# A change to a kernel

A Trainium2 kernel in Tile. Each change is traced through the code before it is run; then its result is given, and at the end why.

## The inputs

From the reference program:

~~~python
D_MODEL = 2048
BATCH = 1
SEQ = 512
DEPTH = 2
GRID_W = 64
CTX_LEN = 256
N_EVEN = (DEPTH + 1) // 2
N_ODD = DEPTH // 2
EPS = 1e-6
ROPE_THETA = 10000.0
ROPE_DIM = 64
QBLOCK = 128
POOL_WINDOWS = (2, 4, 8, 16)
POOL_GROUPS = 4
POOL_W = D_MODEL // 4
POOL_GC = POOL_W // POOL_GROUPS
MLA_HEADS = 12
MLA_NOPE = 128
MLA_VDIM = 128
MLA_QK = MLA_NOPE + ROPE_DIM
MLA_W = MLA_HEADS * MLA_VDIM
Q_RANK = D_MODEL // 4
KV_RANK = D_MODEL // 4
M_HEADS = 4
M_DQK = 128
M_DV = 256
M_QK_W = M_HEADS * M_DQK
M_V_W = M_HEADS * M_DV
M_CHUNK = 64
A_HEADS = 16
A_KV_HEADS = 2
A_HD = 64
A_GROUP = A_HEADS // A_KV_HEADS
A_W = A_HEADS * A_HD
A_KV_W = A_KV_HEADS * A_HD
WINDOW = 128
EV_SIZES = (POOL_W, POOL_W, Q_RANK, KV_RANK, ROPE_DIM, MLA_W)
EV_IN = POOL_W + POOL_W + Q_RANK + KV_RANK + ROPE_DIM + MLA_W
OD_SIZES = (M_QK_W, M_QK_W, M_V_W, M_V_W, 4 * M_HEADS, M_V_W, A_W, A_KV_W, A_KV_W, A_W)
OD_IN = 2 * M_QK_W + 3 * M_V_W + 4 * M_HEADS + 2 * A_W + 2 * A_KV_W
def setup_inputs(seed: int = 0) -> dict:
    key = jax.random.key(seed)
    ks = jax.random.split(key, 24)
    nrm = lambda k, shape, s: jax.random.normal(k, shape, F32) * s
    gain = lambda k, shape: 1.0 + 0.02 * jax.random.normal(k, shape, F32)
    f_bias = jnp.linspace(3.0, 6.0, M_HEADS, dtype=F32)
    gate_off = jnp.concatenate([jnp.zeros((M_HEADS,), F32), f_bias, jnp.zeros((M_HEADS,), F32), f_bias])
    return {
        'x': nrm(ks[0], (BATCH, SEQ, D_MODEL), 1.0),
        'c': nrm(ks[1], (BATCH, D_MODEL), 1.0),
        'ctx': nrm(ks[2], (BATCH, CTX_LEN, D_MODEL), 1.0),
        'c_ctx': nrm(ks[3], (D_MODEL,), 1.0),
        'ada_w': nrm(ks[4], (DEPTH, D_MODEL, 3 * D_MODEL), 0.5 * D_MODEL ** -0.5),
        'ada_b': nrm(ks[5], (DEPTH, 3 * D_MODEL), 0.02),
        'norm_w': gain(ks[6], (DEPTH, D_MODEL)),
        'ev_w_in': nrm(ks[7], (N_EVEN, D_MODEL, EV_IN), D_MODEL ** -0.5),
        'ev_q_norm': gain(ks[8], (N_EVEN, Q_RANK)),
        'ev_kv_norm': gain(ks[9], (N_EVEN, KV_RANK)),
        'ev_w_uq': nrm(ks[10], (N_EVEN, Q_RANK, MLA_HEADS * MLA_QK), Q_RANK ** -0.5),
        'ev_w_ukv': nrm(ks[11], (N_EVEN, KV_RANK, MLA_HEADS * (MLA_NOPE + MLA_VDIM)), KV_RANK ** -0.5),
        'ev_w_pool': nrm(ks[12], (N_EVEN, POOL_GROUPS, POOL_GC, POOL_GC), POOL_GC ** -0.5),
        'ev_pool_scale': gain(ks[13], (N_EVEN, POOL_W)),
        'ev_w_out': nrm(ks[14], (N_EVEN, EV_OUT, D_MODEL), EV_OUT ** -0.5),
        'od_w_in': nrm(ks[15], (N_ODD, D_MODEL, OD_IN), D_MODEL ** -0.5),
        'od_gate_b': gate_off + nrm(ks[16], (N_ODD, 4 * M_HEADS), 0.1),
        'od_head_norm': gain(ks[17], (N_ODD, M_V_W)),
        'od_sink': nrm(ks[18], (N_ODD, A_HEADS), 0.5),
        'od_w_out': nrm(ks[19], (N_ODD, OD_OUT, D_MODEL), OD_OUT ** -0.5),
        'final_norm': gain(ks[20], (D_MODEL,)),
    }
def setup_inputs(seed=0):
    import zlib
    import numpy as np
    out = dict(_drawn_inputs(seed))
    spreads = {}
    factors = {'ada_b': 4.112,
     'norm_w': 8.0,
     'ev_q_norm': 8.0,
     'ev_kv_norm': 8.0,
     'ev_w_uq': 4.655,
     'ev_pool_scale': 8.0,
     'od_head_norm': 8.0,
     'od_sink': 8.0,
     'final_norm': 2.873}
    for name, (base, spread) in spreads.items():
        noise = np.random.default_rng([zlib.crc32(name.encode()), seed]).standard_normal(out[name].shape)
        drawn = base * np.exp(spread * noise) if base else spread * noise
        out[name] = jnp.asarray(drawn.astype(out[name].dtype))
    for name, factor in factors.items():
        out[name] = (out[name] * factor).astype(out[name].dtype)
    return out
~~~

## The kernel

This version passes the check below. Parts that the changes do not touch are left out, as marked.

~~~python
import math
from contextlib import ExitStack
import concourse.bass as bass
import concourse.tile as tile
from concourse import mybir
from concourse._compat import with_exitstack
F32 = mybir.dt.float32
F32R = mybir.dt.float32r
AF = mybir.ActivationFunctionType
ALU = mybir.AluOpType
AX = mybir.AxisListType
PSUM = bass.MemoryType.PSUM
DRAM = bass.MemoryType.DRAM
P = 128
NX = 512
NC = 256
NT = 768
D = 2048
KC = 16
# ... lines 20 to 26 left out
C_ID, C_ONE, C_SEL, C_FOLD, C_N = 0, 128, 256, 258, 290
# ... lines 28 to 30 left out
def tile_hybrid_dit(ctx: ExitStack, tc: tile.TileContext, ts: dict, out: bass.AP, dbg=None, upto=99):
    nc = tc.nc
    T, V, S, G, DM = nc.tensor, nc.vector, nc.scalar, nc.gpsimd, nc.sync
# ... lines 34 to 40 left out
        def tile(self, shape, dt, name, tag, bufs=None):
            if tag == "pm" and "pm" not in self.bufs:
                if not self.one:
                    self.turn ^= 1
                tag = f"pm{self.turn}"
            return self.pool.tile(shape, dt, name=name, tag=tag, bufs=self.bufs[tag])
# ... lines 47 to 51 left out
        def tile(self, shape, dt, name, tag):
            return self.pool.tile(shape, dt, name=name, tag=tag, bufs=self.bufs)
    dpool = ctx.enter_context(tc.tile_pool(name="dscr", bufs=1, space=DRAM))
    cqd = [dpool.tile([P, NT], F32, name=f"cqd{i}") for i in range(4)]
    agd = [dpool.tile([P, NT], F32, name=f"agd{i}") for i in range(12)]
    zd = [dpool.tile([P, NT], F32, name=f"zd{i}") for i in range(16)]
    x1d = [dpool.tile([P, NX], F32, name=f"x1d{i}") for i in range(16)]
    akd = [dpool.tile([P, NT], F32, name=f"akd{i}") for i in range(2)]
# ... lines 60 to 64 left out
    st = cst.tile([P, KC, 32], F32, name="st")
    cc = cst.tile([P, 32], F32, name="cc")
    DM.dma_start(cc, ts["cc"])
    V.memset(st, 0.0)
    S.activation(st[:, :, 0], cc[:, 0:16], AF.Silu)
    S.activation(st[:, :, 1], cc[:, 16:32], AF.Silu)
    vec = cst.tile([P, V_N], F32, name="vec")
    DM.dma_start(vec, ts["vec"])
    con = cst.tile([P, C_N], F32, name="con")
    DM.dma_start(con, ts["con"])
# ... lines 75 to 77 left out
    fold = con[:, C_FOLD : C_FOLD + 32]
    av = [None] * 24
    wp = opool(ctx, "wp")
    tiny = opool(ctx, "tiny")
# ... lines 82 to 84 left out
    def load_w(src, n=1024, w=256, low=V):
        raw = wp.tile([P, 1024], F32, name="wraw", tag="wraw", bufs=3)
        DM.dma_start(raw[:, :n], src)
# ... lines 88 to 90 left out
            wh = wp.tile([P, 512], F32R, name="wh", tag="wh", bufs=4)
# ... lines 92 to 95 left out
    def ada_place(u, pb, n):
        a = cst.tile([P, 4, 2], F32, name=f"av{u}")
        for b4 in range(4):
            sl = slice(32 * b4, 32 * b4 + 32)
            ab = vec[sl, V_AB + 8 * u : V_AB + 8 * u + 8].rearrange("p (b v) -> p b v", v=2)
            V.tensor_tensor(a[sl, :, :n], pb[:, :n, b4::4].rearrange("p v b -> p b v"), ab[:, :, :n], op=ALU.add)
        av[u] = a
    def ada_steps(u, pp, tp, nb=3, nt=2):
        pa = pp.tile([P, 512], F32, name=f"pa{u}", tag="pm")
        for q in range(4):
            at = []
            for i in range(2):
                at.append(tp.tile([P, 2, 512], F32, name=f"at{u}_{q}_{i}", tag="ada", bufs=nb))
                DM.dma_start(at[i], ts["ada"][u, 2 * q + i].rearrange("p (k w) -> p k w", w=512))
            for qd in range(4):
                T.matmul(pa[32 * qd : 32 * qd + 32, :], st[:, 4 * q + qd, :], at[qd // 2][:, qd % 2, :],
                         start=q == 0, stop=q == 3, skip_group_check=True)
            if q == 3:
                tr = tp.tile([P, 16, 32], F32, name=f"ga{u}", tag="ga", bufs=1)
                V.transpose(tr.rearrange("p b r -> p (b r)"), pa)
                yield
                pb = pp.tile([32, 2, 16], F32, name=f"pb{u}", tag="pm")
# ... lines 118 to 123 stand in the diff
        for kc in range(16):
            at = tp.tile([P, 512], F32, name=f"at{u}_{kc}", tag="ada", bufs=nb)
# ... lines 126 to 138 stand in the diff
            tr = tp.tile([P, 512], F32, name="atr", tag=ttag, bufs=tbufs)
            V.transpose(tr, acc[v])
            V.tensor_reduce(red[:, v, :], tr.rearrange("p (b r) -> p b r", r=32), axis=AX.X, op=ALU.add)
            yield
        def finish():
            n = len(acc)
            pb = pp.tile([32, 2, 16], F32, name=f"pb{u}", tag="pm")
            T.matmul(pb[:, :n, :], fold, red[:, :n, :], start=True, stop=True)
            ada_place(u, pb, n)
        return finish
    class Background:
        def __init__(self, units, *args):
            self.it = self.steps(units, args)
        def steps(self, units, args):
            done = None
            for u in units:
                it = ada_vec_steps(u, *args)
                n = 0
                while True:
                    try:
                        next(it)
                    except StopIteration as e:
                        done = e.value
                        break
                    n += 1
                    if n == 16 and done:
                        done()
                    yield
            done()
        def step(self, n=1):
            for _ in range(n):
                next(self.it, None)
        def finish(self):
            for _ in self.it:
                pass
    def rstd_col(ps6, nb, mul=None, bufs=2):
        v1 = tiny.tile([P, 6], F32, name="rs1", tag="rs1", bufs=2)
        V.tensor_scalar(v1[:, :nb], ps6, EPS, None, op0=ALU.add)
        v2 = tiny.tile([P, 6], F32, name="rs2", tag="rs2", bufs=2)
        S.activation(v2[:, :nb], v1[:, :nb], AF.Sqrt)
        v3 = tiny.tile([P, 6], F32, name="rs3", tag="rs3", bufs=2)
        V.reciprocal(v3[:, :nb], v2[:, :nb])
        if mul is not None:
            v4 = tiny.tile([P, 6], F32, name="rs4", tag="rs4", bufs=2)
            V.tensor_scalar(v4[:, :nb], v3[:, :nb], mul, None, op0=ALU.mult)
            v3 = v4
        return v3
    def rows(v3, nb, pp, rb):
        for b0 in range(0, nb, 4):
            n = min(4, nb - b0)
            pb = pp.tile([P, 512], F32, name="prs", tag="pm")
            for b in range(n):
                dg = tiny.tile([P, P], F32, name="dg", tag="dg", bufs=2)
                V.tensor_scalar(dg, ident, v3[:, b0 + b : b0 + b + 1], None, op0=ALU.mult)
                T.matmul(pb[:, b * P : (b + 1) * P], ones, dg, start=b == 0, stop=b == n - 1, skip_group_check=True)
            V.tensor_copy(rb[:, b0 * P : (b0 + n) * P], pb[:, : n * P])
        return rb
    def stat_mm(ps6, sq, nb, d, first=True, last=True):
        col = onesd[d]
        for b in range(nb):
            T.matmul(ps6[:, b : b + 1], sq[:, b * P : (b + 1) * P], col,
                     start=first and b == 0, stop=last and b == nb - 1, skip_group_check=True)
# ... lines 201 to 206 left out
    def h_chunk(j, xt, rb, u0, layer, hh, hl, tp, vs=(0, 1), low=V):
# ... lines 208 to 213 left out
        t = tp.tile([P, PARTS[vs[-1]].stop - n0], F32, name="ht", tag="ht")
# ... lines 215 to 224 left out
    def tmode(px, pc, w, kcs, Hx, Hc, first, last):
        nb = len(px) if px is not None else len(pc)
        for i, kc in enumerate(kcs):
# ... lines 228 to 237 left out
        for i, kc in enumerate(kcs):
# ... lines 239 to 255 left out
        G.tensor_tensor(t2, sw, rope[1], op=ALU.mult)
        V.tensor_tensor(r[:, :NX], t1, t2, op=ALU.add)
    def rtmp(pool, bufs=1):
# ... lines 259 to 262 left out
    def h0_half(name):
        hp = opool(es0, name, side="right")
        for j in range(len(H0), len(H0) + 8):
            H0.append((hp.tile([P, NT], F32R, name=f"h0h{j}"), hp.tile([P, NT], F32R, name=f"h0l{j}")))
    h0_half("hp0")
    pp = ppool(esP, "ppA", px=4, pc=2, pm0=1, pm1=1)
    def new_px(n=1):
        return [pp.tile([P, 512], F32, name="px", tag="px", bufs=4) for _ in range(n)]
    def new_pc():
        return pp.tile([P, 2, 256], F32, name="pc", tag="pc", bufs=2)
# ... lines 273 to 305 left out
    for _ in range(FIRST):
        next(first_unit)
    rb0 = rows(r6, 6, pp, ssq0)
    for _ in first_unit:
# ... lines 310 to 312 left out
    pp.one = True
# ... lines 314 to 322 left out
    with tc.manual_schedule(engines={mybir.EngineType.PE}):
        ht = Ring(sp, 2)
# ... lines 325 to 354 left out
    KH = cp.tile([P, NT], F32R, name="KH")
    KL = cp.tile([P, NT], F32R, name="KL")
    ckv = [(cp.tile([P, NT], F32R, name=f"ckvh{j}"), cp.tile([P, NT], F32R, name=f"ckvl{j}")) for j in range(4)]
    esA = ExitStack()
    ap_ = opool(esA, "phA")
    OX, OC, NP = 8, 8 + NX + 8, 8 + NX + 8 + NC + 8
    def ta(name, n=NT):
        return ap_.tile([P, NP], F32, name=name, tag="ta", bufs=6)[:, :n]
    def c_evac(pairs, ssq):
        res = []
        for px, pc in pairs:
# ... lines 366 to 376 left out
    def c_norm(raw, v3, dst, vcol, tmp, pq, low=V):
# ... lines 378 to 384 left out
    pc = new_pc()
# ... lines 386 to 393 left out
    pp.one = False
    S.copy(kr[:, NX:], pc[:, 0, :])
    split(kr, KH, KL)
    bg = Background(range(8, 14), pp, ap_, 4, "ta", 6)
    def in_group(g, between=(), steps=(1, 1)):
        px, pc = new_px(2), new_pc()
        for kq in range(4):
            w = load_w(win[g, kq])
            bg.step(steps[0])
            tmode(px, [pc[:, b, :] for b in range(2)], w, range(4 * kq, 4 * kq + 4), HX0, HC0, kq == 0, kq == 3)
            bg.step(steps[1])
            if kq < len(between):
                between[kq]()
        return px, pc
    ssq = [ap_.tile([P, NT], F32, name="ssqc", tag="ssqc", bufs=1), 0]
    for g in range(2):
        px, pc = in_group(2 + g, steps=(2, 2))
        for b, r in enumerate(c_evac([(px[b], pc[:, b, :]) for b in range(2)], ssq)):
            G.dma_start(cqd[2 * g + b], r)
    p6 = pp.tile([P, 6], F32, name="cps6", tag="pm")
# ... lines 414 to 417 left out
    def pool_mean(g, px, pc):
        u = ta("pu", NP)
        G.memset(u, 0.0)
        S.copy(u[:, OX : OX + NX], px)
        S.copy(u[:, OC : OC + NC], pc)
        tab = ta("ptab", NP)
        G.dma_start(tab, ts["ptab"][g])
# ... lines 425 to 427 left out
        while n < wdw:
            nxt = ta("psm", NP)
            V.tensor_tensor(nxt[:, : NP - 2 * n + 1], s_[:, : NP - 2 * n + 1], s_[:, n : NP - n + 1], op=ALU.add)
# ... lines 431 to 433 left out
        dd = ta("pdd", NP)
        V.tensor_tensor(dd[:, OX : OX + m], s_[:, OX - hw : OX - hw + m], tab[:, OX : OX + m], op=ALU.mult)
        V.tensor_tensor(dd[:, OX : OX + m], dd[:, OX : OX + m], u[:, OX : OX + m], op=ALU.subtract)
        dh = ap_.tile([P, NP], F32R, name="pdh", tag="pdh", bufs=1)
        dl = ap_.tile([P, NP], F32R, name="pdl", tag="pdl", bufs=1)
        split(dd[:, OX : OX + m], dh[:, OX : OX + m], dl[:, OX : OX + m])
        return dh, dl
    def pool_mix(g, d):
        wpr = ta("wpr", P)
        G.dma_start(wpr, ts["w_pool"][:, g * P : (g + 1) * P])
        wpool = ap_.tile([P, P], F32R, name="wpoolh", tag="wpoolh")
        wpooll = ap_.tile([P, P], F32R, name="wpooll", tag="wpooll")
        split(wpr, wpool, wpooll)
        z = ta("pz")
        for sl, zs_ in ((slice(OX, OX + NX), slice(0, NX)), (slice(OC, OC + NC), slice(NX, NT))):
            qx = pp.tile([P, 512], F32, name="ppx", tag="pm")
            nn = zs_.stop - zs_.start
            for n, (w_, r_) in enumerate(((wpool, d[0]), (wpool, d[1]), (wpooll, d[0]))):
# ... lines 452 to 454 left out
    for pr in range(2):
        px, pc = in_group(4 + 2 * pr, steps=(1, 0))
        ds, zs = [], []
        def mean(b):
            ds.append(pool_mean(2 * pr + b, px[b], pc[:, b, :]))
        def mix(b):
            zs.append(pool_mix(2 * pr + b, ds[b]))
        mean(0)
        qx, qc = in_group(5 + 2 * pr, (lambda: mean(1), lambda: mix(0), lambda: None, lambda: mix(1)), (0, 0))
        for b in range(2):
            t = ta("psg")
            S.activation(t[:, :NX], qx[b], AF.Silu)
            S.activation(t[:, NX:], qc[:, b, :], AF.Silu)
# ... lines 468 to 474 stand in the diff
            S.activation(t[:, NX:], pc[:, b, :], AF.Silu)
            G.dma_start(agd[2 * i + b], t)
    bg.finish()
    esA.close()
    es0.close()
    esP.close()
    esP = ExitStack()
    pp = ppool(esP, "ppM", s2=2, pj=2, pm=2)
    def new_s2():
        return pp.tile([P, 1024], F32, name="s2", tag="s2")
    def new_pj():
        return pp.tile([P, 512], F32, name="pj", tag="pj")
    def new_pm(name="pm"):
        return pp.tile([P, 512], F32, name=name, tag="pm", bufs=2)
# ... lines 489 to 492 left out
    cq = [(cqp.tile([P, NT], F32R, name=f"cqh{j}"), cqp.tile([P, NT], F32R, name=f"cql{j}")) for j in range(4)]
    def tf(name, n=NT):
        return mp.tile([P, NT], F32, name=name, tag="tf", bufs=11)[:, :n]
    raw = []
    for j in range(4):
        raw.append(tf("cqr"))
        DM.dma_start(raw[j], cqd[j])
    c_norm(raw, rq, cq, V_QN, tf, pp, G)
    heads = [dict() for _ in range(12)]
    def tproj(w, src, evac):
        for sl in PARTS:
            t = new_pj()[:, : sl.stop - sl.start]
            for kc in range(4):
                W, L = w[kc]
                h, l = src[kc]
                for n, (w_, r_) in enumerate(((W, h), (W, l), (L, h))):
                    T.matmul(t, w_, r_[:, sl], start=kc == 0 and n == 0, stop=kc == 3 and n == 2)
                    yield sl.stop - sl.start
            with tc.high_priority():
                evac(t, sl)
    def p_nope(head, key):
        w = load_w(ts["ukk" if key == "k" else "uqn"][head], 512, P)
        h = mp.tile([P, NT], F32R, name=f"{key}nh", tag=f"{key}nh", bufs=3)
        l = mp.tile([P, NT], F32R, name=f"{key}nl", tag=f"{key}nl", bufs=3)
        heads[head][key] = (h, l)
        yield from tproj(w, ckv if key == "k" else cq, lambda t, sl: split(t, h[:, sl], l[:, sl]))
    def p_v(p):
        w = load_w(ts["ukv"][p])
        for b0 in (0, 2, 4):
            t = new_pj()
            for kc in range(4):
                for b in range(2):
                    ch, cl = (ckv[kc][i][:, (b0 + b) * P : (b0 + b + 1) * P] for i in range(2))
                    for n, (h_, w_) in enumerate(((ch, w[kc][0]), (ch, w[kc][1]), (cl, w[kc][0]))):
                        T.matmul(t[:, b * 256 : (b + 1) * 256], h_, w_,
                                 start=kc == 0 and n == 0 and b == 0, stop=kc == 3 and n == 2, skip_group_check=True)
                        yield 256
            if b0 == 0:
# ... lines 531 to 533 left out
            for a in range(2):
                vh, vl = heads[2 * p + a]["v"]
                with tc.high_priority():
                    split(tv[:, :, a * P : (a + 1) * P], vh[:, b0 : b0 + 2, :], vl[:, b0 : b0 + 2, :])
    def p_rope(p):
        w = load_w(ts["uqr"][p], 512, P)
# ... lines 540 to 544 left out
                S.copy(rr[:, sl], t)
        yield from tproj(w, cq, evac)
        for a in range(2):
            own, oth = slice(64 * a, 64 * a + 64), slice(64 - 64 * a, 128 - 64 * a)
            q = mp.tile([P, NT], F32R, name="qs", tag="qs", bufs=4)
            S.copy(q[own, :], rr[own, :])
            V.tensor_tensor(q[oth, :], rr[own, :], q[own, :], op=ALU.subtract)
            heads[2 * p + a]["qs"] = q
    def s_stage(un, qi):
        head, u = un
        H = heads[head]
# ... lines 556 to 565 stand in the diff
                T.matmul(s[:, c0 - k0 : c1 - k0], l_, r_[:, c0:c1], start=n == 0, stop=n == 4)
        s = s[:, :nk]
        nm = tiny.tile([P, 1], F32, name="nm", tag="nm", bufs=4)
        pr = tf("pr")
        sm = tiny.tile([P, 1], F32, name="sm", tag="sm", bufs=4)
        rs = tiny.tile([P, 1], F32, name="rs", tag="rs", bufs=4)
        with tc.high_priority():
            V.tensor_reduce(nm, s, axis=AX.X, op=ALU.max, negate=True)
            S.activation(pr[:, :nk], s, AF.Exp, bias=nm, scale=1.0, accum_out=sm)
            V.reciprocal(rs, sm)
            V.tensor_scalar(pr[:, :nk], pr[:, :nk], rs, None, op0=ALU.mult)
        H[(u, qi)] = pr
    def t_stage(un, qi):
        head, u = un
        H = heads[head]
# ... lines 581 to 585 left out
        for b0 in range(0, nk, 4):
            n = min(4, nk - b0)
            tp = new_pm("tp")
            for b in range(n):
                T.transpose(tp[:, b * P : (b + 1) * P], pr[:, (b0 + b) * P : (b0 + b + 1) * P], ident)
            tv = tp[:, : n * P].rearrange("p (b q) -> p b q", q=P)
            with tc.high_priority():
                split(tv, pth[:, b0 : b0 + n, qi * P : (qi + 1) * P], ptl[:, b0 : b0 + n, qi * P : (qi + 1) * P])
    def o_stage(un):
        head, u = un
        H = heads[head]
# ... lines 597 to 599 left out
        if u == 0:
            H["g"] = tf("gt")
            DM.dma_start(H["g"], agd[head])
            H["z"] = tf("zt")
        o = new_pm("om")
        for b in range(nk):
            for n, (v_, p_) in enumerate(((vh, pth), (vh, ptl), (vl, pth))):
                T.matmul(o[:, :256], v_[:, 6 - nk + b, :], p_[:, b, :],
                         start=b == 0 and n == 0, stop=b == nk - 1 and n == 2)
        sl = slice(u * 256, (u + 1) * 256)
        V.tensor_tensor(H["z"][:, sl], o[:, :256], H["g"][:, sl], op=ALU.mult)
        if u == 2:
            G.dma_start(zd[4 + head], H["z"])
    def projections():
        yield from p_v(0)
        yield from p_nope(0, "k")
        yield from p_nope(1, "k")
        yield from p_rope(0)
        yield from p_nope(0, "q")
        yield from p_nope(1, "q")
        for p in range(1, 6):
            yield from p_nope(2 * p, "k")
            yield from p_nope(2 * p, "q")
            yield from p_rope(p)
            yield from p_v(p)
            yield from p_nope(2 * p + 1, "k")
            yield from p_nope(2 * p + 1, "q")
# ... lines 627 to 629 left out
        raw = wp.tile([P, 1024], F32, name="wraw", tag="wraw", bufs=3)
# ... lines 631 to 633 left out
    def zx_pool(name, js):
        zxp = opool(ezx, name, side="right")
        for j in js:
            ZX.append((zxp.tile([P, NX], F32R, name=f"zxh{j}"), zxp.tile([P, NX], F32R, name=f"zxl{j}")))
# ... lines 638 to 655 left out
        p0.extend(new_pj() for _ in range(2))
# ... lines 657 to 675 left out
    with tc.manual_schedule(engines={mybir.EngineType.PE}):
# ... lines 677 to 681 left out
        for i, un in enumerate(units):
# ... lines 683 to 694 left out
    if upto <= 0:
        for j in range(16):
            t = wp.tile([P, NT], F32, name="dbgt", tag="wraw", bufs=3)
            DM.dma_start(t, zd[j])
            DM.dma_start(dbg["z"][j], t)
# ... lines 700 to 702 left out
    x1 = [x1p.tile([P, NT], F32, name=f"x1_{j}") for j in range(KC)]
    ssq1 = [x1p.tile([P, n], F32, name=f"ssq1_{v}") for v, n in enumerate((NX, NC))]
# ... lines 705 to 707 left out
    tz = opool(etz, "tz")
    ZC = [(zcp.tile([P, NC], F32R, name=f"zch{j}"), zcp.tile([P, NC], F32R, name=f"zcl{j}")) for j in range(KC)]
    begun = set()
    def out0_evac(g, vs, px, pc):
        for b in range(2):
            j = 2 * g + b
            xr = tz.tile([P, NT], F32, name="xr", tag="ht", bufs=3)
            sq = tz.tile([P, NT], F32, name="sq1", tag="ht", bufs=3)
            sl = slice(PARTS[vs[0]].start, PARTS[vs[-1]].stop)
            DM.dma_start(xr[:, sl], ts["xT"][j][:, sl])
            ga = av[8 + j // 4]
            for v in vs:
                p_ = px[b] if v == 0 else pc[:, b, :]
                V.scalar_tensor_tensor(x1[j][:, PARTS[v]], p_, ga[:, j % 4, v : v + 1], xr[:, PARTS[v]], op0=ALU.mult, op1=ALU.add)
            if 0 in vs:
                G.dma_start(x1d[j], x1[j][:, :NX])
            S.activation(sq[:, sl], x1[j][:, sl], AF.Square)
            for v in vs:
                if v not in begun:
                    G.tensor_copy(ssq1[v], sq[:, PARTS[v]])
                    begun.add(v)
                else:
                    (G if j < KC - 1 else V).tensor_tensor(ssq1[v], ssq1[v], sq[:, PARTS[v]], op=ALU.add)
    def zc_load(q):
        raw = wp.tile([P, 1024], F32, name="wraw", tag="wraw", bufs=3)
        for i in range(4):
            j = 4 * q + i
            zr = raw[:, NC * i : NC * i + NC]
            DM.dma_start(zr, zd[j][:, NX:])
            split(zr, *ZC[j], low=G if i == 3 else V)
    for n, _ in enumerate(first):
        if n == 30:
            zc_load(0)
    out0_evac(0, (0,), p0, None)
# ... lines 742 to 748 stand in the diff
        for kq in range(4):
# ... lines 750 to 756 stand in the diff
    def stats1(v):
        nb = (4, 2)[v]
        p6 = pp.tile([P, 6], F32, name="ps6b", tag="pm")
        stat_mm(p6[:, :nb], ssq1[v], nb, D)
        rows(rstd_col(p6[:, :nb], nb), nb, pp, ssq1[v])
    JOINT = range(1, 6)
    for g in JOINT:
# ... lines 764 to 774 stand in the diff
            h_chunk(j, x1[j], ssq1, 12, 1, *((HX[j][i], None) for i in range(2)), Ring(tz, 3), (0,), G if j % 2 else V)
            if j % 4:
                yield
    hxs = hx_chunks()
    for g in (0, 6, 7):
        out0(g, (1,), hxs)
    for _ in hxs:
        pass
    etz.close()
    ezc.close()
    odw = ts["od_in"]
    G_MQ, G_AQ, G_AZ = 6, 8, 12
    def x_group_t(g):
        px = new_px(2)
# ... lines 789 to 798 left out
    for i in range(2):
        for b, px in enumerate(x_group_t(G_MQ + i)):
            q = htp.tile([P, NX], F32, name="mqt", tag="mqt", bufs=2)
            S.mul(q, px, M_SCALE)
            G.dma_start(qxd[2 * i + b], q)
# ... lines 804 to 808 left out
    DM.dma_start(con2, ts["con2"])
# ... lines 810 to 818 left out
    pcs = [new_pc() for _ in range(2)]
# ... lines 820 to 822 left out
    for kq in range(8):
        w = load_w(ts["od_mv0"][kq], 544, 272)
# ... lines 825 to 828 left out
    for b in range(6):
        src = allp[b] if b < 4 else allc[b - 4]
        V.tensor_tensor(GT[:, b, :], src[:, 256:272], gb, op=ALU.add)
    def vx_store(h, parts):
# ... lines 833 to 836 left out
        G.dma_start(vxd[h], t)
# ... lines 838 to 847 left out
    for i in range(2):
        px, pc = new_px(2), new_pc()
# ... lines 850 to 873 left out
    S.activation(g2, g1, AF.Exp, scale=-1.0)
    V.tensor_scalar(g3, g2, 1.0, None, op0=ALU.add)
    S.activation(g4, g3, AF.Ln)
    V.tensor_scalar(g1, g3, 1.0, None, op0=ALU.subtract)
    V.tensor_tensor(g1, g2, g1, op=ALU.subtract)
    V.reciprocal(g2, g3)
    V.tensor_tensor(g1, g1, g2, op=ALU.mult)
    V.tensor_tensor(g4, g4, g1, op=ALU.add)
    V.tensor_scalar(g3, fc, 0.0, None, op0=ALU.min)
# ... lines 883 to 887 left out
        return pp.tile(shape, F32, name=name, tag="pm", bufs=2)
# ... lines 889 to 908 left out
        V.tensor_reduce(mx, ar, axis=AX.X, op=ALU.max)
        V.tensor_tensor(m0r[d], pt_, mx, op=ALU.max)
# ... lines 911 to 913 left out
        S.activation(wr, ar, AF.Exp, bias=nm0, scale=1.0)
# ... lines 915 to 930 left out
    pm0 = pmt("pm0", [P, 2, 4])
    for d in range(2):
        dg4 = gs.tile([4, 4], F32, name="dg4", tag="dg4", bufs=2)
        V.tensor_scalar(dg4, ident[0:4, 0:4], m0r[d], None, op0=ALU.mult)
        T.matmul(pm0[:, d, :], ones[0:4, :], dg4, start=d == 0, stop=d == 1, skip_group_check=True)
# ... lines 936 to 938 left out
    for d in range(2):
# ... lines 940 to 957 left out
        for b in range(4):
            T.matmul(ptr[:, b : b + 1], LF[:, b, d, :], ones[:, 0:1], start=b == 0, stop=b == 3, skip_group_check=True)
        tr = gs.tile([4, 4], F32, name="tr", tag="tr", bufs=2)
        V.tensor_copy(tr, ptr)
        M = gs.tile([4, 4, P], F32, name="Mr", tag="Mr", bufs=1)
        carry = m0r[d]
        for b in order:
# ... lines 965 to 967 left out
            V.tensor_tensor(nxt, M[:, b, last : last + 1], tr[:, b : b + 1], op=ALU.add)
            carry = nxt
        G.memset(negM[d].bitcast(F32), 0.0)
        V.tensor_scalar(negM[d][0:4], M, -1.0, None, op0=ALU.mult)
        nM = gs.tile([4, 4, P], F32, name="nM", tag="cmx", bufs=2)
        V.tensor_scalar(nM, M, -1.0, None, op0=ALU.mult)
# ... lines 974 to 979 left out
    V.tensor_tensor(mcol, mcol, beta, op=ALU.add)
    S.activation(enm, mcol, AF.Exp, scale=-1.0)
    mB = gp.tile([P, 4, 2, 4], F32, name="mB")
    BI = gp.tile([P, 16, 2, 4], F32, name="BI")
    for d in range(2):
        order = (0, 1, 2, 3) if d == 0 else (3, 2, 1, 0)
        V.tensor_copy(mB[:, order[0], d, :], m0b[:, d, :])
        for i in range(3):
            V.tensor_tensor(mB[:, order[i + 1], d, :], mB[:, order[i], d, :], tot[:, order[i], d, :], op=ALU.add)
        for i in range(4):
            s_ = order[i]
            V.tensor_copy(BI[:, 4 * s_ + s_, d, :], rho[:, s_, d, :])
            for k in range(i, 3):
                V.tensor_tensor(BI[:, 4 * s_ + order[k + 1], d, :], BI[:, 4 * s_ + order[k], d, :], tot[:, order[k], d, :], op=ALU.add)
    eg.close()
    ea = ExitStack()
    bg = Background(range(20, 24), pp, opool(ea, "ada1"), 4, "atr", 1)
    def mv_group(h):
        px, pc = new_px(2), new_pc()
# ... lines 999 to 1007 stand in the diff
    def ctx_state(h, vc):
        for d in range(2):
            wv = cm.tile([P, 2, 258], F32, name="wv", tag="wv", bufs=1)
            for b in range(2):
                V.tensor_scalar(wv[:, b, :], vc[:, b, :], wcol[:, b, d, h : h + 1], None, op0=ALU.mult)
            wh = cm.tile([P, 2, 258], F32R, name="wvh", tag="wvh", bufs=1)
            wl = cm.tile([P, 2, 258], F32R, name="wvl", tag="wvl", bufs=1)
            split(wv, wh, wl)
            pc0 = pmt("pc0", [P, 258])
            for b in range(2):
                kh, kl = (m_[:, b, h * P : (h + 1) * P] for m_ in mkc)
                for n, (k_, w_) in enumerate(((kh, wh), (kh, wl), (kl, wh))):
                    T.matmul(pc0, k_, w_[:, b, :], start=b == 0 and n == 0, stop=b == 1 and n == 2)
            split(pc0, C0[4 * d + h][0], C0[4 * d + h][1])
    ctx_state(0, vc)
    for h in range(1, 4):
        ctx_state(h, mv_group(h))
# ... lines 1025 to 1031 stand in the diff
    for b in range(2):
        t = cm.tile([P, NX], F32, name="akx", tag="kxt", bufs=2)
        S.copy(t, px[b])
        G.dma_start(akd[b][:, :NX], t)
    t = cm.tile([P, 2, NC], F32, name="akc", tag="vxt", bufs=1)
    S.copy(t, pc)
    for b in range(2):
        G.dma_start(akd[b][:, NX:], t[:, b, :])
    if upto <= 2:
        for i in range(8):
            t = cm.tile([P, 258], F32, name="dbg2", tag="wv", bufs=1)
            V.tensor_tensor(t, C0[i][0], C0[i][1], op=ALU.add)
            DM.dma_start(dbg["c0"][i], t)
        DM.dma_start(dbg["LF"], LF)
        DM.dma_start(dbg["II"], II)
        DM.dma_start(dbg["enm"], enm)
        DM.dma_start(dbg["mB"], mB)
        for d in range(2):
            DM.dma_start(dbg["negM"][d], negM[d])
# ... lines 1051 to 1056 left out
    pp = ppool(esP, "ppL", px=4, pm=4)
    def pm4(name, shape):
        return pp.tile(shape, F32, name=name, tag="pm", bufs=4)
# ... lines 1060 to 1064 left out
    DM.dma_start(selr[0:36], ts["selh"])
    selh = lp.tile([36, 4, P], F32R, name="selh")
    S.copy(selh.rearrange("p h t -> p (h t)"), selr[0:36])
    def m_q(h):
        q = lp.tile([P, NX], F32, name="mq", tag="mq", bufs=1)
        DM.dma_start(q, qxd[h])
        qh = lp.tile([P, NX], F32R, name="mqh", tag="mqh", bufs=1)
        ql = lp.tile([P, NX], F32R, name="mql", tag="mql", bufs=1)
        split(q, qh, ql)
        return q, qh, ql
    def m_oz(h):
        oz = lp.tile([P, 4, 256], F32, name="oz", tag="oz", bufs=2)
        px = new_px(4)
        for kq in range(8):
            w = load_w(ts["od_oz"][h, kq], 1024, 512)
# ... lines 1080 to 1082 left out
        for b in range(4):
# ... lines 1084 to 1087 left out
            V.tensor_tensor(oz[:, b, :], oz[:, b, :], sz[:, c : c + 256], op=ALU.mult)
        return oz
    def m_kv(h):
        kr_ = lt("mkr")
        DM.dma_start(kr_, kxd[h])
        kh = lp.tile([P, NX], F32R, name="mkh", tag="mkh", bufs=1)
        kl = lp.tile([P, NX], F32R, name="mkl", tag="mkl", bufs=1)
        split(kr_, kh, kl)
# ... lines 1096 to 1105 left out
    def m_head(h, q, kv, oz):
        q32, qh, ql = q
        kh, kl, vh, vl = kv
# ... lines 1109 to 1127 left out
        for s_ in range(4):
            sc = pm4("sc", [P, 512])
            ks = slice(s_ * P, (s_ + 1) * P)
# ... lines 1131 to 1146 left out
        hs = lp.tile([P, 4, 256], F32, name="hs", tag="hs", bufs=1)
# ... lines 1148 to 1194 left out
    for b, px in enumerate(x_group_t(G_AQ)):
        S.copy(aq0[b], px)
    for b, px in enumerate(x_group_t(G_AZ)):
# ... lines 1198 to 1202 left out
    pp = ppool(esP, "ppW", px=2, s2=2, pm=1, po=1)
    def new_px2(n=2):
        return [pp.tile([P, 512], F32, name="px", tag="px", bufs=2) for _ in range(n)]
    def new_w2():
        return pp.tile([P, 1024], F32, name="s2", tag="s2", bufs=2)
# ... lines 1208 to 1210 left out
    def wt(name, n):
        return ap2.tile([P, NT], F32, name=name, tag="wt", bufs=8)[:, :n]
    def wq_split(src):
# ... lines 1214 to 1216 left out
        for a in range(2):
            own, oth = slice(64 * a, 64 * a + 64), slice(64 - 64 * a, 128 - 64 * a)
# ... lines 1219 to 1221 left out
            res.append(q)
        return res
    qs, zg = {}, {}
    def steps(px, w, kcs, bs, Hs, first, last):
        for b in bs:
            for i, kc in enumerate(kcs):
                W, L = (t[:, b * P : (b + 1) * P] for t in w[i])
                for n, (w_, r_) in enumerate(((W, 0), (W, 1), (L, 0))):
                    T.matmul(px[b], w_, Hs[kc][r_], start=first and i == 0 and n == 0, stop=last and i == len(kcs) - 1 and n == 2)
                    yield
    def w_proj(i):
        for g in (G_AQ + i, G_AZ + i):
            px = new_px2()
            if g < G_AZ:
                qs[i] = []
            else:
                zg[i] = ap2.tile([P, 2, NX], F32, name="wzg", tag="wzg", bufs=2)
            for kq in range(4):
                w = load_w(odw[g, kq])
                kcs = range(4 * kq, 4 * kq + 4)
                for b in range(2):
                    yield from steps(px, w, kcs, (b,), HX, kq == 0, kq == 3)
                    if kq == 3 and g < G_AZ:
                        qs[i] += wq_split(px[b])
                    elif kq == 3:
                        S.activation(zg[i][:, b, :], px[b], AF.Silu)
    def w_bounds(nb):
        b0, b1 = max(0, nb - 1), min(4, nb + 2)
        return b0, b1, (b1 - b0) * P
    class Softmax:
        def __init__(self, i, nb):
            self.i, self.nb, self.prs = i, nb, []
            self.nmx = tiny.tile([P, 4], F32, name="wmx", tag="wmx", bufs=2)
            self.ssm = tiny.tile([P, 4], F32, name="wsm", tag="wsm", bufs=2)
        def heads(self, pair):
            i, nb = self.i, self.nb
            g = i // 2
            b0, b1, nl = w_bounds(nb)
            nk = nl + NC
            mk = (msk[:, P:], msk, msk, msk3)[nb]
# ... lines 1262 to 1273 stand in the diff
                V.tensor_tensor_reduce(pr[:, :nk], s[:, 512 - nl : 768], mk[:, :nk], 1.0, -3e38, ALU.add, ALU.max, mx)
                V.scalar_tensor_tensor(self.nmx[:, a : a + 1], mx, -A_SCALE, nsink[:, 4 * i + a : 4 * i + a + 1], op0=ALU.mult, op1=ALU.min)
                S.activation(pr[:, :nk], pr[:, :nk], AF.Exp, bias=self.nmx[:, a : a + 1], scale=A_SCALE, accum_out=self.ssm[:, a : a + 1])
                self.prs.append(pr)
        def end(self):
            i = self.i
            nk = w_bounds(self.nb)[2] + NC
            es = tiny.tile([P, 4], F32, name="wes", tag="wes", bufs=2)
            V.tensor_tensor(es, self.nmx, vec[:, V_SINK + 4 * i : V_SINK + 4 * i + 4], op=ALU.add)
            S.activation(es, es, AF.Exp)
            V.tensor_tensor(es, es, self.ssm, op=ALU.add)
            r3 = tiny.tile([P, 4], F32, name="wr3", tag="wr3", bufs=2)
            V.reciprocal(r3, es)
            for a in range(4):
                if a % 2:
                    S.mul(self.prs[a][:, :nk], self.prs[a][:, :nk], r3[:, a : a + 1])
                else:
                    V.tensor_scalar(self.prs[a][:, :nk], self.prs[a][:, :nk], r3[:, a : a + 1], None, op0=ALU.mult)
    def out_steps(g, px):
        for kq in range(4):
# ... lines 1294 to 1297 left out
            w = load_w(ts["od_out"][g, kq])
            yield from steps(px, w, range(4 * kq, 4 * kq + n), range(2), Z, kq == 0, False)
        ends.append((px, w[2:]))
    def z_load(j):
        raw = wp.tile([P, 1024], F32, name="wraw", tag="wraw", bufs=3)
        for i in range(2):
            DM.dma_start(raw[:, 512 * i : 512 * i + 512], z1d[j + i])
            h, l = Z[j + i]
            V.tensor_copy(h, raw[:, 512 * i : 512 * i + 512])
            G.tensor_tensor(l, raw[:, 512 * i : 512 * i + 512], h, op=ALU.subtract)
    def fillers():
        nonlocal Z, ezf
        for i in range(1, 4):
            yield from w_proj(i)
# ... lines 1312 to 1315 left out
        pxs.append(new_px2())
        yield from out_steps(0, pxs[0])
        for g in (1, 2):
            t = new_w2()
            pxs.append([t[:, :512], t[:, 512:]])
            yield from out_steps(g, pxs[g])
# ... lines 1322 to 1325 left out
    def run(n):
        for _ in range(n):
            next(fill, None)
    with tc.manual_schedule(engines={mybir.EngineType.PE}):
        run(PRE)
    KHw = [ap2.tile([P, NT], F32R, name=f"KHw{g}") for g in range(2)]
    KLw = [ap2.tile([P, NT], F32R, name=f"KLw{g}") for g in range(2)]
    akr, avr = (wt(f"ak{b}", NT) for b in range(2))
    DM.dma_start(akr, akd[0])
    DM.dma_start(avr, akd[1])
    kro = wt("kro", NT)
# ... lines 1337 to 1346 left out
    for b0 in (0, 4):
# ... lines 1348 to 1361 left out
    qs[0] = [q for r in aq0 for q in wq_split(r)]
    zg[0] = az0
    def w_values(i, nb, kc, prs, st_):
        g = i // 2
        b0, b1, nl = w_bounds(nb)
        nb_ = b1 - b0
        qq = slice(nb * P, (nb + 1) * P)
# ... lines 1369 to 1425 left out
        for _ in fill:
            pass
        for px, w in ends:
# ... lines 1429 to 1436 left out
    def out_evac(g, px, sl=slice(0, NX)):
        for b in range(2):
# ... lines 1439 to 1441 left out
            ga = av[20 + j // 4]
# ... lines 1443 to 1450 left out
    def finish(sl):
        n = sl.stop - sl.start
        p6 = pp.tile([P, 6], F32, name="ps6c", tag="pm")
        stat_mm(p6[:, :2], ssq2[:, sl], 2, D)
        rb = rows(rstd_col(p6[:, :2], 2), 2, pp, fp.tile([P, n], F32, name="rb2", tag="rb2", bufs=2))
        for j in range(0, KC, 2):
            o = fp.tile([P, 2, n], F32, name="ot", tag="ot", bufs=8)
            for i in range(2):
                (G if j in (4, 8, 12) and i else V).tensor_tensor(o[:, i, :], x2[j + i][:, sl], rb, op=ALU.mult)
            DM.dma_start(out[j : j + 2, :, sl].rearrange("j p t -> p j t"), o)
# ... lines 1461 to 1464 left out
    pp = ppool(esP, "ppF", px=4, pm=2)
    for g in range(3, 7):
        px = new_px(2)
# ... lines 1468 to 1473 left out
        px = [p_[:, :256] for p_ in new_px(2)]
# ... lines 1475 to 1491 left out
def pack(inputs):
# ... lines 1493 to 1498 left out
    ada = []
# ... lines 1500 to 1541 left out
        for hf in range(2):
# ... lines 1543 to 1580 left out
def kernel(**inputs):
# ... lines 1582 to 1587 left out
    arrays, ts = {}, {}
    for name, a in pack(inputs).items():
        arrays[f"in_{name}_dram"] = a
        ts[name] = nc.dram_tensor(f"in_{name}_dram", a.shape, _mybir.dt.from_np(a.dtype), kind="ExternalInput").ap()
# ... lines 1592 to 1597 left out
~~~

## The check

Each version is built for the chip and then run in the instruction-level simulator with its race detector on. The run must end, and the outputs must be finite and agree with the reference within bounds. A version can fail by a data race, a semaphore race, a deadlock, NaN or inf, wrong values, a read of memory that it has not written, or a refusal by the build. The simulator fills memory that was never written with NaN and refuses most reads of bytes that still belong to an earlier tile. Tile gives a tile its slot at its first write; tiles of one tag take their slots in the order in which the code first writes them, while other ready work may be reordered; a deadlock over slots is found when the kernel is built.

## Change 1, to the kernel above

~~~diff
--- before.py
+++ after.py
@@ -118,6 +118,24 @@
                 T.matmul(pb, fold, tr[:, :, 0:2].rearrange("p b v -> p v b"), start=True, stop=True)
                 ada_place(u, pb, 2)
             yield
+    def ada_pe_steps(u, pp, tp, nb):
+        pa = pp.tile([P, 512], F32, name=f"pa{u}", tag="pm")
+        for q in range(4):
+            at = []
+            for i in range(4):
+                kc = 4 * q + i
+                at.append(tp.tile([P, 512], F32, name=f"at{u}_{kc}", tag="ada", bufs=nb))
+                DM.dma_start(at[i], ts["ada"][u, kc // 2][:, (kc % 2) * 512 : (kc % 2) * 512 + 512])
+            for qd in range(4):
+                T.matmul(pa[32 * qd : 32 * qd + 32, :], st[:, 4 * q + qd, :], at[qd], start=q == 0, stop=q == 3, skip_group_check=True)
+            if q == 3:
+                tr = tp.tile([P, 16, 32], F32, name=f"ga{u}", tag="acc0", bufs=1)
+                V.transpose(tr.rearrange("p b r -> p (b r)"), pa)
+                yield
+                pb = pp.tile([32, 2, 16], F32, name=f"pb{u}", tag="pm")
+                T.matmul(pb, fold, tr[:, :, 0:2].rearrange("p b v -> p v b"), start=True, stop=True)
+                ada_place(u, pb, 2)
+            yield
     def ada_vec_steps(u, pp, tp, nb, ttag, tbufs):
         both = u < 20
         acc = [tp.tile([P, 512], F32, name=f"acc{u}_{v}", tag=f"acc{v}", bufs=1) for v in range(2 if both else 1)]
@@ -126,13 +144,11 @@
             DM.dma_start(at, ts["ada"][u, kc // 2][:, (kc % 2) * 512 : (kc % 2) * 512 + 512])
             if kc == 0:
                 V.tensor_scalar(acc[0], at, st[:, kc, 0:1], None, op0=ALU.mult)
+                if both:
+                    S.mul(acc[1], at, st[:, kc, 1:2])
             else:
-                V.scalar_tensor_tensor(acc[0], at, st[:, kc, 0:1], acc[0], op0=ALU.mult, op1=ALU.add)
-            if both:
-                m = acc[1] if kc == 0 else at
-                S.mul(m, at, st[:, kc, 1:2])
-                if kc:
-                    G.tensor_tensor(acc[1], acc[1], m, op=ALU.add)
+                for v, a in enumerate(acc):
+                    V.scalar_tensor_tensor(a, at, st[:, kc, v : v + 1], a, op0=ALU.mult, op1=ALU.add)
             yield
         red = tiny.tile([P, 2, 16], F32, name="red", tag="red", bufs=2)
         for v in range(len(acc)):
@@ -468,7 +484,11 @@
             V.tensor_tensor(t, zs[b], t, op=ALU.mult)
             G.dma_start(zd[2 * pr + b], t)
     for i in range(6):
-        px, pc = in_group(8 + i, steps=(2, 1) if i < 4 else (2, 2))
+        if i < 2:
+            pe = ada_pe_steps(18 + i, pp, ap_, 4)
+            px, pc = in_group(8 + i, (lambda: next(pe), lambda: next(pe), lambda: next(pe), lambda: (next(pe), next(pe))), (0, 0))
+        else:
+            px, pc = in_group(8 + i, steps=(2, 2))
         for b in range(2):
             t = ta("sag")
             S.activation(t[:, :NX], px[b], AF.Silu)
@@ -556,10 +576,9 @@
         (kh, kl), (qh, ql), qs = H["k"], H["q"], H["qs"]
         k0 = 0 if u < 2 else NX
         nk = NT - k0
-        hs = slice(64 * (head % 2), 64 * (head % 2) + 64)
         s = new_s2()
         qq = slice(u * 256 + qi * P, u * 256 + qi * P + P)
-        prs = ((qh[:, qq], kh), (qh[:, qq], kl), (ql[:, qq], kh), (qs[:, qq], KH), (qs[hs, qq], KL[hs]))
+        prs = ((qh[:, qq], kh), (qh[:, qq], kl), (ql[:, qq], kh), (qs[:, qq], KH), (qs[:, qq], KL))
         for n, (l_, r_) in enumerate(prs):
             for c0 in range(k0, NT, 512):
                 c1 = min(c0 + 512, NT)
@@ -742,7 +761,7 @@
     esP.close()
     esP = ExitStack()
     pp = ppool(esP, "ppO", px=4, pc=2, pm=2)
-    bg = Background(range(14, 20), pp, tz, 4, "ht", 3)
+    bg = Background(range(14, 18), pp, tz, 4, "ht", 3)
     def out0(g, vs, between=None):
         px = new_px(2) if 0 in vs else None
         pc = new_pc() if 1 in vs else None
@@ -750,7 +769,7 @@
             w = load_w(ts["ev_out"][g, kq])
             if g == 1 and kq < 3:
                 zc_load(kq + 1)
-            bg.step(4)
+            bg.step(3)
             tmode(px, pc and [pc[:, b, :] for b in range(2)], w, range(4 * kq, 4 * kq + 4), ZX, ZC, kq == 0, kq == 3)
             next(between, None) if between else None
         out0_evac(g, vs, px, pc)
@@ -764,11 +783,11 @@
         out0(g, (0, 1))
     for g in (6, 7):
         out0(g, (0,))
-    bg.finish()
     ezx.close()
     ehx, ehc, eht = (ExitStack() for _ in range(3))
     hxp = opool(ehx, "hx", side="right")
     HX = [(hxp.tile([P, NX], F32R, name=f"hxh{j}"), hxp.tile([P, NX], F32R, name=f"hxl{j}")) for j in range(KC)]
+    bg.finish()
     stats1(0)
     def hx_chunks():
         for j in range(KC):
@@ -999,9 +1018,10 @@
         pv = [px[b // 2][:, 256 * (b % 2) : 256 * (b % 2) + 256] for b in range(4)]
         for kq in range(4):
             w = load_w(odw[1 + h, kq])
-            bg.step(5)
             kcs = range(4 * kq, 4 * kq + 4)
+            bg.step(2)
             kmode(pv, w, kcs, HX, kq == 0, kq == 3, 2)
+            bg.step(3)
             kmode([pc[:, b, :] for b in range(2)], w, kcs, HC, kq == 0, kq == 3, 2)
         vx_store(h, [p_.rearrange("p (a b) -> p a b", b=256) for p_ in px])
         return vc_store([pc])
@@ -1025,7 +1045,7 @@
     px, pc = new_px(2), new_pc()
     for kq in range(4):
         w = load_w(odw[5, kq])
-        bg.step(4)
+        bg.step(2)
         tmode(px, [pc[:, b, :] for b in range(2)], w, range(4 * kq, 4 * kq + 4), HX, HC, kq == 0, kq == 3)
     bg.finish()
     ea.close()
@@ -1262,12 +1282,10 @@
             qq = slice(nb * P, (nb + 1) * P)
             ss_ = [new_w2() for _ in pair]
             for a, s in zip(pair, ss_):
-                T.matmul(s[:, 512 - nl : 512], qs[i][a][:, qq], KHw[g][:, b0 * P : b1 * P], start=True, stop=False)
-                T.matmul(s[:, 512:768], qs[i][a][:, qq], KHw[g][:, NX:], start=True, stop=False)
-            for dst, ks in ((slice(512 - nl, 512), slice(b0 * P, b1 * P)), (slice(512, 768), slice(NX, NT))):
-                for a, s in zip(pair, ss_):
-                    hf = slice(64 * (a % 2), 64 * (a % 2) + 64)
-                    T.matmul(s[:, dst], qs[i][a][hf, qq], KLw[g][hf, ks], start=False, stop=True)
+                q = qs[i][a][:, qq]
+                for n, K in enumerate((KHw[g], KLw[g])):
+                    T.matmul(s[:, 512 - nl : 512], q, K[:, b0 * P : b1 * P], start=n == 0, stop=n == 1)
+                    T.matmul(s[:, 512:768], q, K[:, NX:], start=n == 0, stop=n == 1)
             for a, s in zip(pair, ss_):
                 pr = wt("wpr_", 640)
                 mx = tiny.tile([P, 1], F32, name="wm1", tag="wm1", bufs=4)
~~~

### Trace

1. The diff, hunk by hunk.
 - Hunk 1 adds `ada_pe_steps`: a `pa` tile and a `pb` tile of PSUM tag "pm", `at` tiles of tag "ada" (bufs=nb), and a `tr` tile of tag "acc0" (bufs=1).
 - Hunk 2 moves the second accumulator of `ada_vec_steps` from S and G to V; it touches `acc[0]`, `acc[1]` and `at`.
 - Hunk 3 runs units 18 and 19 through `ada_pe_steps` inside `in_group(8)` and `in_group(9)`, with background steps (0, 0); the other four groups step (2, 2).
 - Hunk 4 takes all 128 partitions of `qs` and `KL` in `s_stage`.
 - Hunks 5 and 6 shorten the second Background to `range(14, 18)` and step it 3 instead of 4.
 - Hunk 7 moves `bg.finish()` below the `HX` tiles.
 - Hunks 8 and 9 redistribute steps in `mv_group` and in the `odw[5]` loop.
 - Hunk 10 uses all partitions of `KLw` in the window scores.

2. Operands of `ada_pe_steps`. `st[:, 4 * q + qd, :]` is [128, 32] and `at[qd]` is [128, 512]. The output `pa[32 * qd : 32 * qd + 32, :]` starts at partition 0, 32, 64 or 96 and fills one 2 KiB bank. Each of the four quadrants has its own group, started at q == 0 and stopped at q == 3. By the Trainium skill (the PSUM page) the written bits are cleared per bank and quadrant, so the four groups do not clear each other. For q=2, i=3, kc is 11, which reads `ts["ada"][u, 5][:, 512:1024]`, the slice that the vector form takes for kc 11. The arithmetic closes.

3. Yields of `ada_pe_steps`. q=0, 1 and 2 end in the outer `yield`. q=3 stops at the inner `yield` after `V.transpose`. The next call makes `pb`, calls `ada_place` and stops at the outer `yield`. Five calls are therefore needed. `between` makes 1 + 1 + 1 + 2 = 5 calls, so `av[18]` and `av[19]` are set. The lambdas are called inside the same trip of `i`, so the late binding of `pe` is harmless.

4. Tag "acc0" with one slot: is a background accumulator alive when `tr` is first written? One unit of `ada_vec_steps` yields 16 times for kc and 2 more times for the reductions, 18 in all. Where a unit ends, `Background.steps` goes straight into the next unit within the same step, so units cost 18 steps each.

 Steps before the loop `for i in range(6)`: two groups with `steps=(2, 2)` give 2 × 4 × 4 = 32. Two groups with `steps=(1, 0)` give 2 × 4 = 8. The two `in_group(5 + 2 * pr, ..., (0, 0))` give none. The total is 40. Units 8 and 9 use 36, so unit 10 has had 4 steps, kc = 0 to 3. Its `acc10_0` holds the only "acc0" slot, and it has 12 accumulations and a transpose still to come.

5. Order on that tag. Code order is `acc10_0`, `tr` of unit 18, `tr` of unit 19, then `acc11_0`. The first write of `tr` of unit 18, `V.transpose(tr..., pa)`, needs `acc10_0` released. That release comes after all accesses of `acc10_0`, among them `V.scalar_tensor_tensor(a, at, ...)` for kc = 4 to 15 and `V.transpose(tr, acc[v])`. These are coded only in the i = 2 group and later, because groups 8 and 9 step (0, 0).

 Lateness in code is not by itself a cycle, since ready work may be moved ahead. The question is whether those later accesses can become ready without `tr`.

6. Tag "ada", four slots. The new tiles and the background tiles share it in `ap_`: `Background(range(8, 14), pp, ap_, 4, "ta", 6)` and `ada_pe_steps(18 + i, pp, ap_, 4)`. First writes go in code order: `at10_0` to `at10_3`, 16 tiles of unit 18, 16 tiles of unit 19, then `at10_4`. So `at10_4` cannot be loaded until unit 19's tiles have passed through the four slots, and those are freed only by unit 19's matmuls into its `pa`.

7. Tag "pm". `pp` is "ppA" with `pm0=1, pm1=1`, and `pp.one = False` has been set, so every request flips `self.turn`. From unit 18 on the requests are `pa18`, `pb18`, `pa19`, `pb19`. Neither `in_group` nor the printed evacuation lines request "pm", and `done()` cannot run since the background is not stepped. With `pa18` on pm-x, `pb18` is on the other and `pa19` is on pm-x again. `pa19`'s first matmul therefore waits for `pa18` to be released, and its last reader is `V.transpose(tr..., pa)` of unit 18.

8. Closing the chain: `tr` of unit 18 waits for `acc10_0`. The last uses of `acc10_0` need `at10_4`. `at10_4` needs the slots of unit 19's `at` tiles. Those need the matmuls into `pa19`. `pa19` needs `pa18` released. `pa18` needs `tr` of unit 18 written. This is a cycle, and reordering of ready work cannot break it, because each link is either a data dependence or the order of one tag.

 Could left-out lines step `bg` so that unit 10 is not half done? That would need a total of exactly 36 or 54, or the equivalent at a unit boundary. All printed steps give 40, and no printed line hints at another.

9. Hunk 2: at kc = 0 both accumulators are written whole, and afterwards each is updated in place by V with a [P, 1] scalar. `at` is now only read. This closes.

10. Hunk 4: `S.copy(q[own, :], ...)` and `V.tensor_tensor(q[oth, :], ...)` write all 128 rows of `qs`, and `split(kr, KH, KL)` writes all of `KL`. `KH` is already contracted over 128 rows against the same `qs`, so the extra half adds the low-by-low product. This is finite and tiny.

11. Hunks 5 to 7: units 14 to 17 need 72 steps. Seven groups before the finish give 7 × 4 × 3 = 84, so `bg.finish()` has nothing left to do. `av[18]` and `av[19]` would come from hunk 3, so `h_chunk(..., 12, ...)` has its eight units.

12. Hunks 8 and 9: units 20 to 23 cost 17 steps each, 68 in all, and `mv_group` still steps 5 per kq. Removing 2 per kq from the last loop is covered by `bg.finish()`. Hunk 10 keeps one start and one stop per bank region; the writes of `KLw` are in left-out lines.

13. Weighing: the one fault found is the "acc0" slot taken by `tr` while unit 10 holds it, closed into a cycle by "ada" and "pm". It does not depend on timing and would be met when slots are assigned, before any value is computed. The remaining hunks close. The forecast is a slot deadlock found at the build.

Verdict before the run: it deadlocks (chance of passing: 6 in 100).

### Result

The version deadlocked.

~~~text
DeadlockException: Deadlock detected!
Tile dg_5242 (needed by I-5243, InstTensorScalarPtr from kernel.py::208) is waiting for a slot of tag 'dg' (without tag= or offset=, a tile's tag is its name) of pool 'tiny' (bufs=2); all of that tag's slots are held by dg_5236, dg_5239.
Tile ga18_3606 (needed by I-3607, InstStreamTranspose from kernel.py::133) is waiting for a slot of tag 'acc0' of pool 'phA' (bufs=1); all of that tag's slots are held by acc10_0_2763.
Tile at19_4_3755 (needed by I-3756, InstDMACopy from kernel.py::128) is waiting for a slot of tag 'ada' of pool 'phA' (bufs=4); all of that tag's slots are held by at19_0_3685, at19_1_3687, at19_2_3689, at19_3_3691.
Tile pa19_3684 (needed by I-3693, InstMatmult from kernel.py::130) is waiting for a slot of tag 'pm0' of pool 'ppA' (bufs=1); all of that tag's slots are held by pa18_3383.
Tile px_4552 (needed by I-4575, InstMatmult from kernel.py::250) is waiting for a slot of tag 'px' (without tag= or offset=, a tile's tag is its name) of pool 'ppA' (bufs=4); all of that tag's slots are held by px_3924, px_3925, px_4239, px_4240.
Tile pc_4554 (needed by I-4576, InstMatmult from kernel.py::252) is waiting for a slot of tag 'pc' (without tag= or offset=, a tile's tag is its name) of pool 'ppA' (bufs=2); all of that tag's slots are held by pc_3926, pc_4241.
Tile wh_4707 (needed by I-4709, InstTensorCopy from kernel.py::83) is waiting for a slot of tag 'wh' (without tag= or offset=, a tile's tag is its name) of pool 'wp' (bufs=4); all of that tag's slots are held by wh_4557, wh_4561, wh_4633, wh_4637.
Tile wraw_4946 (needed by I-4947, InstDMACopy from kernel.py::87) is waiting for a slot of tag 'wraw' (without tag= or offset=, a tile's tag is its name) of pool 'wp' (bufs=3); all of that tag's slots are held by wraw_4705, wraw_4779, wraw_4871.
If the tiles on a line above must be live at the same time, raise bufs= for their tag or give some of them another tag.
  line 1611, in kernel: with _tile.TileContext(nc) as tc:
~~~

## Trying a fix

Steps 4 to 8 found this fault: `ga18_3606` is the added `tr`, refused "acc0" by `acc10_0_2763`; `at19_4_3755` and `pa19_3684` are the "ada" and "pm0" links. `tr` needs a slot no half-done unit holds; "ta" has six of 792 floats.

~~~diff
--- before.py
+++ after.py
@@ -130,5 +130,5 @@
                 T.matmul(pa[32 * qd : 32 * qd + 32, :], st[:, 4 * q + qd, :], at[qd], start=q == 0, stop=q == 3, skip_group_check=True)
             if q == 3:
-                tr = tp.tile([P, 16, 32], F32, name=f"ga{u}", tag="acc0", bufs=1)
+                tr = tp.tile([P, 16, 32], F32, name=f"ga{u}", tag="ta", bufs=6)
                 V.transpose(tr.rearrange("p b r -> p (b r)"), pa)
                 yield
~~~

`tr` now waits only for earlier "ta" tiles, whose readers need nothing from unit 10's remaining steps. `pa18` is then released, `pa19` runs, and the "ada" slots pass on to `at10_4`. The 512 floats fit a 792-float slot and add no space. The risk is a hidden fault in the other hunks or in left-out users of "ta"; the printed counts close, so passing is likely. Chance of passing: 88 in 100.

The patched version passed the check.

The pass confirms that moving `tr` off "acc0" cures the fault; the patched version was not run on a chip. "`tr` now waits only for earlier "ta" tiles" is too narrow: it also waits for the matmuls into `pa18`. Some users of "ta" stand in left-out lines, so that their readers need nothing from unit 10 rests on the passing build, not on the printed code alone. The change stays whole, but `tr` now competes for the six "ta" slots. A tag "ga" as in `ada_steps` would need 512 floats more per partition; it was not run.

## Why change 1 failed

The rule comes from the stated check: tiles of one tag are first written in code order. Reordering ready work therefore cannot carry a later tile past an earlier one that waits for its slot. Before the change "acc0" belonged to the Background, whose own steps released it, and `ada_steps` gives its `tr` a tag of its own, "ga".

On a chip. The build stops while the instructions are being ordered, so no program exists and nothing reaches a chip.

The trace in hindsight. Step 4 decided it, and steps 5 to 8 close the ring as the message prints it.

Step 8 says "a total of exactly 36 or 54". That is too narrow: at 35 or 53 the step for v = 0 has already coded `V.transpose(tr, acc[v])`, so "acc0" can be released.

The first result settles step 8's doubt about left-out background steps, since it names unit 10's accumulator as the holder. The patched version passes with the other hunks as they were, which bears out step 13 on them as a whole, though no run tested one alone. Step 10 takes the filling of `kr` from left-out lines, and step 12 leaves the writes of `KLw` to them.

To carry over. When new work borrows a tag from a generator that is stepped in pieces, count the steps to see whether the generator is paused holding every slot of that tag, and whether its remaining work needs another tag that the new work is first to use.
